# A change to a kernel

A Trainium2 kernel in Tile for eight cores. Each change is traced through the code before it is run; then its result is given, and at the end why.

## The inputs

From the reference program:

~~~python
D_MODEL = 1024
BATCH = 1
SEQ = 512
DEPTH = 2
GRID_W = 64
Q_BLOCK = 128
HEAD_DIM = 64
EPS = 1e-6
A_HEADS = 8
A_KV_HEADS = 2
A_GROUP = A_HEADS // A_KV_HEADS
A_WIDTH = A_HEADS * HEAD_DIM
A_KV_WIDTH = A_KV_HEADS * HEAD_DIM
ROPE_THETA = 10000.0
B_WIDTH = D_MODEL // 2
B_GROUPS = 8
CONV_WIDTH = 31
EVEN_IN = A_WIDTH + 2 * A_KV_WIDTH + 2 * B_WIDTH
EVEN_MIX = A_WIDTH + B_WIDTH
C_HEADS = 8
C_HEAD_DIM = D_MODEL // (2 * C_HEADS)
C_WIDTH = 2 * C_HEADS * C_HEAD_DIM
ODD_IN = 3 * C_WIDTH
REL_BUCKETS = 32
REL_MAX_DIST = 128
MOE_GROUPS = 4
MOE_PER_GROUP = 8
MOE_EXPERTS = MOE_GROUPS * MOE_PER_GROUP
MOE_TOPK = 2
MOE_HIDDEN = 512
MOE_BLOCK = 128
N_EVEN = (DEPTH + 1) // 2
N_ODD = DEPTH // 2
kernel_name = 'hybrid_gqa_conformer_diffattn_hmoe_encoder'
~~~

The reference program's inputs, by name, type and shape, before any split over the cores:

~~~text
x: bfloat16 [1, 512, 1024]
norm_mix: bfloat16 [2, 1024]
norm_ffn: bfloat16 [2, 1024]
norm_final: bfloat16 [1024]
ev_w_in: bfloat16 [1, 1024, 1792]
ev_q_norm: bfloat16 [1, 64]
ev_k_norm: bfloat16 [1, 64]
ev_conv_w: bfloat16 [1, 31, 512]
ev_conv_b: bfloat16 [1, 512]
ev_gn_g: bfloat16 [1, 512]
ev_gn_b: bfloat16 [1, 512]
ev_w_out: bfloat16 [1, 1024, 1024]
od_w_in: bfloat16 [1, 1024, 3072]
od_lam_q1: bfloat16 [1, 64]
od_lam_k1: bfloat16 [1, 64]
od_lam_q2: bfloat16 [1, 64]
od_lam_k2: bfloat16 [1, 64]
od_subln: bfloat16 [1, 128]
od_w_out: bfloat16 [1, 1024, 1024]
rel_bias: bfloat16 [32, 8]
moe_w_group: bfloat16 [2, 1024, 4]
moe_b_group: bfloat16 [2, 4]
moe_w_expert: bfloat16 [2, 1024, 32]
moe_b_expert: bfloat16 [2, 32]
moe_w1: bfloat16 [2, 32, 1024, 512]
moe_w3: bfloat16 [2, 32, 1024, 512]
moe_w2: bfloat16 [2, 32, 512, 1024]
~~~

## The kernel

This version passes the check below. Parts that the changes do not touch are left out, as marked.

~~~python
import math
import numpy as np
import concourse.bass as bass
from concourse import mybir
F32 = mybir.dt.float32
BF = mybir.dt.bfloat16
I32 = mybir.dt.int32
ALU = mybir.AluOpType
ACT = mybir.ActivationFunctionType
AX = mybir.AxisListType
ET = mybir.EngineType
GROUPS = [list(range(8))]
LAM_INIT = 0.8 - 0.6 * math.exp(-0.3)
def input_shard_spec():
    a8 = ("core_a", "core_b", "hbm")
    return {
        "rel_bias": (None, a8),
        "ev_conv_w": (None, None, a8),
        "ev_conv_b": (None, a8),
        "ev_gn_g": (None, a8),
        "ev_gn_b": (None, a8),
    }
def _bucket(rel):
    nb, max_exact = 16, 8
    ret = np.where(rel > 0, nb, 0)
    n = np.abs(rel)
    nf = np.maximum(n, 1).astype(np.float32)
    large = max_exact + (
        np.log(nf / np.float32(max_exact)) / np.float32(math.log(128 / max_exact)) * np.float32(nb - max_exact)
    ).astype(np.int32)
    large = np.minimum(large, nb - 1)
    return ret + np.where(n < max_exact, n, large)
def _constants():
# ... lines 34 to 44 left out
    cf[:, 256:288] = np.tile(64.0 * np.arange(4) + 1, 8)[None, :]
    cf[:, 288:352] = (p[:, None] % 64 == np.arange(64)[None, :]) - 1.0 / 64
    cf[:, 352:368] = np.tile(64 + 128.0 * np.arange(4), 4)[None, :]
# ... lines 48 to 65 left out
def kernel(tc, ins, outs):
    import ml_dtypes
    nc = tc.nc
    ins = {k: v[tuple(slice(None) for _ in v.shape)] for k, v in ins.items()}
    pin = [False]
    class Ordered:
        def __init__(self, eng):
            self.eng = eng
        def __getattr__(self, name):
            f = getattr(self.eng, name)
            if not pin[0] or not callable(f):
                return f
            def call(*a, **k):
                r = f(*a, **k)
                if isinstance(r, bass.BassInstruction):
                    tc.keep_in_program_order(r)
                return r
            return call
    V, S, T, P, D = (Ordered(e) for e in (nc.vector, nc.scalar, nc.tensor, nc.gpsimd, nc.sync))
# ... lines 85 to 90 left out
    bvec_d = nc.dram_tensor("bvec_scratch", [1, 1024], BF)
# ... lines 92 to 94 left out
    with contextlib.ExitStack() as es:
        cpool = es.enter_context(tc.tile_pool(name="consts", bufs=1))
        wpool = es.enter_context(tc.tile_pool(name="weights", bufs=1))
        sp = es.enter_context(tc.tile_pool(name="work", bufs=1))
        sm = es.enter_context(tc.tile_pool(name="small", bufs=1))
        s2p = es.enter_context(tc.tile_pool(name="mid", bufs=2))
        psp = es.enter_context(tc.psum_pool(name="ps", bufs=8))
        def ps(dt=F32):
            return psp.tile([128, 512 if dt == F32 else 1024], dt, tag="ps", name="ps")
        pin[0] = True
        rowa = cpool.tile([8, 128], BF, name="rowa")
        P.dma_start(out=rowa[:], in_=ins["norm_mix"][0:1].rearrange("l (k p) -> (l k) p", p=128))
        rowq = sp.tile([1, 128], BF, name="rowq")
        P.dma_start(out=rowq[:, 0:64], in_=ins["ev_q_norm"])
        P.dma_start(out=rowq[:, 64:128], in_=ins["ev_k_norm"])
        cB = cpool.tile([128, 896], BF, name="cB")
        D.dma_start(out=cB[:], in_=cb_d[:, :])
        win = ins["ev_w_in"][0].rearrange("(k p) n -> p k n", p=128)
        wz = wpool.tile([128, 8, 384], BF, tag="wz", name="wz")
        kvh = pid_sp // 4
        x = ins["x"]
        xf = sp.tile([128, 4, 1024], BF, tag="bigA", name="xf")
# ... lines 117 to 122 left out
        rope = sp.tile([128, 2, 4, 64], F32, tag="f1", name="rope")
        D.dma_start(out=rope[:].rearrange("p a c d -> p (a c d)"), in_=rope_d[:, :])
        cF = cpool.tile([128, 536], F32, name="cF")
# ... lines 126 to 128 left out
        rows = cpool.tile([36, 128], BF, name="rows")
        V.memset(rows[:], 0.0)
        cw2 = cpool.tile([16, 128], BF, name="cw2")
        V.memset(cw2[:], 0.0)
        rowp = sp.tile([1, 72], BF, name="rowp")
        rown = sp.tile([1, 1024], BF, tag="hT", name="rown")
        lamv = cpool.tile([1, 4, 64], BF, name="lamv")
        rbc = cpool.tile([32, 1], BF, name="rbc")
        ohs = sp.tile([32, 1024], BF, tag="oneT", name="ohs")
        wrb = sp.tile([128, 2, 8, 36], BF, tag="xb", name="wrb")
        P.dma_start(out=cw2[0:16, 0:64], in_=ins["ev_conv_w"][0, 0:31:2, :])
        P.dma_start(out=cw2[0:15, 64:128], in_=ins["ev_conv_w"][0, 1:31:2, :])
        P.dma_start(out=rows[33:34, 64:128], in_=ins["ev_gn_g"])
        P.dma_start(out=rows[34:35, 64:128], in_=ins["ev_gn_b"])
        P.dma_start(out=rows[35:36, 64:128], in_=ins["ev_conv_b"])
# ... lines 144 to 157 left out
        xown = sp.tile([128, 512], BF, name="xown")
        for dh in range(2):
            D.dma_start(out=xown[dh * 64:(dh + 1) * 64, :],
                        in_=x[0, bass.ds(pid_sp * 64, 64), dh * 512:(dh + 1) * 512])
        pin[0] = False
        def after(inst, *deps):
            for d in deps:
                tc.add_manual_dep(inst.ins, d.ins.name,
                                  mybir.DependencyInfo(mybir.DependencyClass.Sync, mybir.DependencyReason.DATA),
                                  reason="dma window")
        def load(which, gate=()):
            for f in which:
                after(f(), *gate)
        def moe_tiles():
            return (wpool.tile([128, 4, 8, 512], BF, tag="w1", name="w1"),
                    wpool.tile([128, 4, 8, 512], BF, tag="w3", name="w3"),
                    wpool.tile([128, 4, 4, 1024], BF, tag="w2", name="w2"))
        def moe_loads(l, tiles):
            res = []
            for t, n in zip(tiles, ("moe_w1", "moe_w3", "moe_w2")):
                res.append([
                    (lambda t=t, n=n, g=g: D.dma_start(
                        out=t[:, g],
                        in_=ins[n][l, bass.ds(pid_sp + g * 8, 1)].rearrange("o (k p) n -> p (o k) n", p=128)))
                    for g in range(4)])
            return res
        wout = wpool.tile([128, 8, 1024], BF, tag="wout", name="wout")
        wo = ins["ev_w_out"][0].rearrange("(s r p) n -> s p r n", s=2, p=64)
        moe_w = moe_tiles()
# ... lines 187 to 189 left out
        identB = cB[:, 0:128]
        identF = cF[:, 0:128]
        flip = [0]
        def evac(out, in_, scale=None):
            flip[0] ^= 1
            if flip[0]:
                if scale is None:
                    V.tensor_copy(out, in_)
                else:
                    V.tensor_scalar(out, in_, scale, None, ALU.mult)
            else:
                if scale is None:
                    S.copy(out, in_)
                else:
                    S.activation(out, in_, ACT.Copy, scale=scale)
        def rsq(ap):
            n = ap.free_size()
            mh = cF[:, 528:528 + n]
            if len(ap.shape) == 3:
                mh = mh.rearrange("p (a b) -> p a b", a=ap.shape[1])
            P.tensor_tensor(ap, ap, mh, ALU.pow)
        def rstd_of(xt):
            junk = sm.tile([128, 512], BF, name="junk")
            ss = sm.tile([128, 1], F32, name="ss")
            S.activation(junk[:], xt, ACT.Square, accum_out=ss[:])
            pq = ps()
            T.matmul(pq[:, 0:1], lhsT=cF[:, 128:256], rhs=ss[:], start=True, stop=True)
            r = sm.tile([128, 1], F32, name="rstd")
            V.tensor_scalar(r[:], pq[:, 0:1], 1e-6, None, ALU.add)
            rsq(r[:])
            return r
        def normalise(pn, pes, smes, ch):
            rse = s2p.tile([128, 1], F32, name="rse")
            V.reciprocal(rse[:], smes[ch][:])
            V.tensor_scalar(pn[:, ch, :], pes[ch][:], rse[:], None, ALU.mult)
        def transpose_p(pT, pn, kcs):
            for kc in kcs:
                px = ps(BF)
                for ch in range(4):
                    T.transpose(px[:, ch * 128:(ch + 1) * 128], pn[:, ch, kc * 128:(kc + 1) * 128], identB)
                evac(pT[:, kc, :], px[:, 0:512])
        def exchange(dst, src, **kw):
            with tc.collective(replica_groups=GROUPS, shared_outs=[dst], sems=1) as cc:
                (r,) = cc.sems
                n = cc.remote_dma_broadcast_einops(dst, src, remote_sem=r, **kw)
                cc.wait_inc(r, 16, acquire=[dst])
        def out_proj(mix, wt, xres, name, hook):
            po = ps()
            for r in range(8):
                for dh in range(2):
                    mm = T.matmul(po[dh * 64:(dh + 1) * 64, :], lhsT=mix[:, r, :],
                                  rhs=wt[:, r, dh * 512:(dh + 1) * 512], start=(r == 0), stop=(r == 7))
                    if r == 0 and dh == 0:
                        hook(mm)
            xo = sp.tile([128, 512], F32, tag=name, name=name)
            V.tensor_tensor(xo[:], po[:], xres, ALU.add)
            return xo
        def moe(l, x1, weights, name, hook):
            w1, w3, w2 = weights
            px = ps()
            for c in range(4):
                T.transpose(px[:, c * 128:(c + 1) * 128], x1[:, c * 128:(c + 1) * 128], identF)
            r = rstd_of(x1[:])
            xT = sp.tile([128, 4, 2, 2, 64], F32, tag="f2", name="xT")
            pxv = px[:].rearrange("p (c h t) -> p c h t", c=4, h=2)
            V.tensor_copy(xT[:, :, :, 0, :], pxv)
            S.copy(xT[:, :, :, 1, :], pxv)
            msg = sp.tile([128, 512], BF, tag="msg", name="msg")
            V.tensor_scalar(msg[:], x1[:], r[:], None, ALU.mult)
# ... lines 259 to 263 left out
            lg = sm.tile([128, 36], F32, name="lg")
            V.scalar_tensor_tensor(lg[:], plg[:, 0:36], r[:], gbc[:, l * 36:l * 36 + 36], ALU.mult, ALU.add)
            gm = sm.tile([128, 1], F32, name="gm")
            V.reduce_max(gm[:], lg[:, 0:4], axis=AX.X)
            oh = sm.tile([128, 4], F32, name="oh")
            V.tensor_scalar(oh[:], lg[:, 0:4], gm[:], 1.0, ALU.is_ge, ALU.subtract)
            em = sm.tile([128, 32], F32, name="em")
# ... lines 271 to 273 left out
            m8 = sm.tile([128, 8], F32, name="m8")
            V.max(m8[:], em[:])
            nm = sm.tile([128, 2], F32, name="nm")
            V.tensor_scalar(nm[:, 0:1], m8[:, 0:1], -1.0, None, ALU.mult)
            V.tensor_scalar(nm[:, 1:2], gm[:], -1.0, None, ALU.mult)
            ee = sm.tile([128, 32], F32, name="ee")
            S.activation(ee[:], em[:], ACT.Exp, bias=nm[:, 0:1])
            ge = sm.tile([128, 4], F32, name="ge")
            gs = sm.tile([128, 1], F32, name="gs")
            S.activation(ge[:], lg[:, 0:4], ACT.Exp, bias=nm[:, 1:2], accum_out=gs[:])
            ex = sm.tile([128, 32], F32, name="ex")
            den = sm.tile([128, 1], F32, name="den")
            V.scalar_tensor_tensor(ex[:], em[:], m8[:, 1:2], ee[:], ALU.is_ge, ALU.mult, accum_out=den[:])
            dg = sm.tile([128, 1], F32, name="dg")
            V.tensor_tensor(dg[:], den[:], gs[:], ALU.mult)
            rd = sm.tile([128, 1], F32, name="rd")
            V.reciprocal(rd[:], dg[:])
            gmsg = sm.tile([128, 32], BF, name="gmsg")
            V.tensor_scalar(gmsg[:], ex[:], rd[:], None, ALU.mult)
            ev = sp.tile([128, 8, 512], BF, tag="bigB", name="ev")
            gev = sm.tile([128, 8, 32], BF, name="gev")
# ... lines 295 to 297 left out
                cc.remote_dma_broadcast_einops(gev[:], gmsg[:], remote_sem=rb, repeat="R p f -> S p R f")
                cc.wait_inc(rb, 16, acquire=[gev[:]])
                cc.wait_inc(ra, 16, acquire=[ev[:]])
            gl = sm.tile([128, 8, 4], F32, name="gl")
            hk = V.tensor_copy(gl[:], gev[:].rearrange("p r (g i) -> p r g i", g=4)[:, :, :, bass.ds(pid_v, 1)]
                          .rearrange("p r g o -> p r (g o)"))
            hook(hk)
            M = sm.tile([128, 9, 4], BF, name="M")
            V.memset(M[:, 8, :], 0.0)
            V.tensor_scalar(M[:, 0:8, :], gl[:], 0.0, None, ALU.is_gt)
            gt = sm.tile([128, 8], BF, name="gt")
            with nc.allow_low_precision(reason="one nonzero term"):
                V.reduce_sum(gt[:], gl[:], axis=AX.X)
            pp = ps()
            pv = pp[:, 0:36].rearrange("p (r e) -> p r e", e=4)
# ... lines 313 to 317 left out
            rk = sm.tile([128, 9, 4], F32, name="rk")
            V.tensor_copy(rk[:], pv)
            t1 = sm.tile([128, 8, 4], F32, name="t1")
            V.scalar_tensor_tensor(t1[:], rk[:, 0:8, :], 64.0, M[:, 0:8, :], ALU.is_lt, ALU.mult)
            t2 = sm.tile([128, 8, 4], F32, name="t2")
            V.tensor_tensor(t2[:], rk[:, 0:8, :], cF[:, 256:288].rearrange("p (r e) -> p r e", e=4), ALU.add)
            t3 = sm.tile([128, 8, 4], F32, name="t3")
            V.tensor_tensor(t3[:], t1[:], t2[:], ALU.mult)
            slot = sm.tile([128, 8], F32, name="slot")
            V.reduce_sum(slot[:], t3[:], axis=AX.X)
            oneh = sp.tile([128, 8, 256], BF, tag="oneh", name="oneh")
            for R in range(8):
                V.tensor_scalar(oneh[:, R, :], cB[:, 256:512], slot[:, R:R + 1], None, ALU.is_equal)
            nr4 = sm.tile([128, 4, 4], F32, name="nr4")
            V.tensor_tensor(nr4[:], rk[:, 8, :].unsqueeze(2).to_broadcast([128, 4, 4]),
                            cF[:, 352:368].rearrange("p (e k) -> p e k", e=4), ALU.is_gt)
            nr = sm.tile([128, 4], F32, name="nr")
            V.reduce_sum(nr[:], nr4[:], axis=AX.X)
            cum = sm.tile([128, 5], F32, name="cum")
# ... lines 337 to 339 left out
            bs = sm.tile([128, 4], F32, name="bs")
            V.tensor_scalar(bs[:], cum[:, 0:4], 128.0, -63.0, ALU.mult, ALU.add)
            o1 = sm.tile([128, 8, 4], F32, name="o1")
            V.scalar_tensor_tensor(o1[:], rk[:, 0:8, :], 64.0, M[:, 0:8, :], ALU.is_ge, ALU.mult)
            o2 = sm.tile([128, 8, 4], F32, name="o2")
            V.tensor_tensor(o2[:], rk[:, 0:8, :], bs[:].unsqueeze(1).to_broadcast([128, 8, 4]), ALU.add)
            V.tensor_tensor(o2[:], o2[:], o1[:], ALU.mult)
            ovs = sm.tile([128, 8], F32, name="ovs")
            V.reduce_sum(ovs[:], o2[:], axis=AX.X)
            ej = sm.tile([1, 8, 4], F32, name="ej")
            V.tensor_tensor(ej[:], cum[0:1, 1:5].unsqueeze(1).to_broadcast([1, 8, 4]),
                            cF[0:1, 368:400].rearrange("p (j e) -> p j e", e=4), ALU.is_le)
            ejs = sm.tile([1, 9], F32, name="ejs")
            V.reduce_sum(ejs[:, 0:8], ej[:], axis=AX.X)
            V.tensor_copy(ejs[:, 8:9], cum[0:1, 4:5])
            eji = sm.tile([1, 9], I32, name="eji")
            V.tensor_copy(eji[:], ejs[:])
            def gather(oh_t, n, xg):
                for c in range(4):
                    pgs = [ps(), ps()]
                    for R in range(8):
                        for dh in range(2):
                            h = slice(dh * 64, dh * 64 + 64)
                            T.matmul(pgs[dh][:, 0:n], lhsT=ev[h, R, c * 128:(c + 1) * 128], rhs=oh_t[h, R, :],
                                     start=(R == 0), stop=(R == 7))
                    for dh in range(2):
                        k = dh * 4 + c
                        evac(xg[:, k, :], pgs[dh][:, 0:n], scale=cols[:, 16 + l * 8 + k:17 + l * 8 + k])
            xg = sp.tile([128, 8, 256], BF, tag="xg", name="xg")
            gather(oneh, 256, xg)
            oneT = sp.tile([128, 2, 512], BF, tag="oneT", name="oneT")
            gsl = sm.tile([128, 2], F32, name="gsl")
# ... lines 372 to 381 left out
            def act_pair(hT, p1, p3, n):
                for o in range(0, n, 256):
                    q = slice(o, o + 256)
                    th = s2p.tile([128, 256], F32, tag="pe0", name="th")
                    S.activation(th[:], p1[:, q], ACT.Tanh, scale=0.5)
                    sg = s2p.tile([128, 256], F32, tag="pe1", name="sg")
                    V.scalar_tensor_tensor(sg[:], th[:], 1.0, p1[:, q], ALU.add, ALU.mult)
                    V.scalar_tensor_tensor(hT[:, q], sg[:], 0.5, p3[:, q], ALU.mult, ALU.mult)
            hT = sp.tile([128, 4, 4, 64], BF, tag="hT", name="hT")
# ... lines 391 to 399 left out
            ysl = sp.tile([128, 2, 1024], BF, tag="ysl", name="ysl")
            for pr_ in range(2):
                for dh in range(2):
                    py = ps()
                    for m in range(4):
                        for q in range(2):
                            T.matmul(py[q * 64:(q + 1) * 64, :], lhsT=hT[:, pr_ * 2 + q, m, :],
                                     rhs=w2[:, pr_ * 2 + q, m, dh * 512:(dh + 1) * 512],
                                     start=(m == 0), stop=(m == 3))
                    evac(ysl[:, pr_, dh * 512:(dh + 1) * 512], py[:], scale=gsl[:, pr_:pr_ + 1])
            ysrc = sp.tile([128, 8, 512], BF, tag="bigA", name="ysrc")
            for s in range(8):
                pc_ = ps()
                for sc in range(2):
                    for dh in range(2):
                        T.matmul(pc_[dh * 64:(dh + 1) * 64, :], lhsT=oneT[:, sc, s * 64:(s + 1) * 64],
                                 rhs=ysl[:, sc, dh * 512:(dh + 1) * 512], start=(sc == 0), stop=(sc == 1))
                evac(ysrc[:, s, :], pc_[:])
            nrv = nc.values_load(eji[0:1, 8:9], min_val=0, max_val=8,
                                 skip_runtime_bounds_check_because="a core has at most 512 tokens over 4 experts")
            with tc.For_i(0, nrv, 1) as j:
                ee_ = nc.values_load(eji[0:1, bass.ds(j, 1)], engines=(ET.PE,), min_val=0, max_val=3,
                                     skip_runtime_bounds_check_because="expert index of a counted round")
                oho = sp.tile([128, 8, 128], BF, tag="oneh", name="oho")
                for R in range(8):
                    V.tensor_scalar(oho[:, R, :], cB[:, 256:384], ovs[:, R:R + 1], None, ALU.is_equal)
                V.tensor_scalar(ovs[:], ovs[:], -128.0, None, ALU.add)
                xo = sp.tile([128, 8, 128], BF, tag="xg", name="xo")
                gather(oho, 128, xo)
                ooT = sp.tile([128, 512], BF, tag="oneT", name="ooT")
# ... lines 430 to 436 left out
                gso = sm.tile([128, 1], F32, name="gso")
# ... lines 438 to 445 left out
                ho = sp.tile([128, 4, 128], BF, tag="hT", name="ho")
                act_pair(ho[:].rearrange("p m s -> p (m s)"), pht[0][:], pht[1][:], 512)
                yo = sp.tile([128, 1024], BF, tag="ysl", name="yo")
# ... lines 449 to 461 left out
            yrec = sp.tile([128, 8, 512], BF, tag="bigB", name="yrec")
# ... lines 463 to 466 left out
            x2 = sp.tile([128, 512], F32, tag=name, name=name)
            V.tensor_tensor(x2[:], psu[:], x1[:], ALU.add)
            return x2
        pin[0] = True
        pa = ps(BF)
        T.transpose(pa[:, 0:8], rowa[:], identB[0:8, 0:8])
        colA = cpool.tile([128, 8], F32, name="colA")
        V.tensor_copy(colA[:], pa[:, 0:8])
        pr = ps()
        T.matmul(pr[:, 0:128], lhsT=cB[0:1, 640:768], rhs=rowq[:], start=True, stop=True)
        gqk = cpool.tile([128, 128], F32, name="gqk")
        V.tensor_copy(gqk[:], pr[:, 0:128])
        wlo = sp.tile([128, 8, 128], BF, tag="xg", name="wlo")
        whi = sp.tile([128, 8, 320], BF, tag="oneh", name="whi")
        for k in range(8):
            S.activation(whi[:, k, 0:128], wz[:, k, 0:128], ACT.Copy, scale=colA[:, k:k + 1])
            V.scalar_tensor_tensor(wlo[:, k, :], wz[:, k, 0:128], colA[:, k:k + 1], whi[:, k, 0:128],
                                   ALU.mult, ALU.subtract)
        hT0 = sp.tile([128, 8, 512], BF, tag="bigB", name="hT0")
        for k in range(8):
            px = ps(BF)
            for ch in range(4):
                T.transpose(px[:, ch * 128:(ch + 1) * 128], xf[:, ch, k * 128:(k + 1) * 128], identB)
            if k % 3 == 2:
                S.copy(hT0[:, k, :], px[:, 0:512])
            else:
                V.tensor_copy(hT0[:, k, :], px[:, 0:512])
        V.tensor_tensor(whi[:, :, 128:192], wz[:, :, 128:192], colA[:].unsqueeze(2).to_broadcast([128, 8, 64]),
                        ALU.mult)
        rg = cpool.tile([128, 4, 2, 64], F32, tag="rg", name="rg")
        rs = cpool.tile([128, 4, 2, 64], F32, name="rs")
        for i in range(2):
            gi = gqk[:, i * 64:(i + 1) * 64]
            P.tensor_tensor(rg[:, :, i, :], rope[:, 0], gi.unsqueeze(1).to_broadcast([128, 4, 64]), ALU.mult)
            g4 = gi.rearrange("p (h s j) -> p h s j", h=2, s=2)
            r4 = rope[:, 1].rearrange("p c (h s j) -> p c h s j", h=2, s=2)
            o4 = rs[:, :, i, :].rearrange("p c (h s j) -> p c h s j", h=2, s=2)
            for s in range(2):
                for h in range(2):
                    P.tensor_tensor(o4[:, :, h, s, :], r4[:, :, h, s, :],
                                    g4[:, h, 1 - s, :].unsqueeze(1).to_broadcast([128, 4, 16]), ALU.mult)
        ss4 = sm.tile([128, 4], F32, name="ss4")
        junk4 = sp.tile([128, 1024], BF, tag="ysl", name="junk4")
        for ch in range(4):
            S.activation(junk4[:], xf[:, ch, :], ACT.Square, accum_out=ss4[:, ch:ch + 1])
        pzs = [ps(), ps()]
        for ch in range(4):
            pz, c = pzs[ch // 2], ch % 2
            for k in range(8):
                T.matmul(pz[:, c * 192:(c + 1) * 192], lhsT=hT0[:, k, ch * 128:(ch + 1) * 128],
                         rhs=whi[:, k, 0:192], start=(k == 0), stop=False)
                T.matmul(pz[:, c * 192:c * 192 + 128], lhsT=hT0[:, k, ch * 128:(ch + 1) * 128],
                         rhs=wlo[:, k, :], start=False, stop=(k == 7))
        V.tensor_tensor(whi[:, :, 192:320], wz[:, :, 192:320], colA[:].unsqueeze(2).to_broadcast([128, 8, 128]),
                        ALU.mult)
        pag = ps()
        for k in range(8):
            T.matmul(pag[:], lhsT=whi[:, k, 192:320], rhs=hT0[:, k, :], start=(k == 0), stop=(k == 7))
        rs4 = sm.tile([128, 4], F32, name="rs4")
        V.tensor_scalar(rs4[:], ss4[:], 1.0 / 1024, 1e-6, ALU.mult, ALU.add)
        ep4 = sm.tile([128, 4], F32, name="ep4")
        V.tensor_scalar(ep4[:], rs4[:], 1e-6, None, ALU.mult)
        rsq(rs4[:])
        prx = ps()
        for ch in range(4):
            T.matmul(prx[:, ch * 128:(ch + 1) * 128], lhsT=rs4[:, ch:ch + 1].to_broadcast([128, 128]), rhs=identF,
                     start=True, stop=True)
        mixs = sp.tile([128, 512], BF, tag="mixs", name="mixs")
        hp = sp.tile([128, 544], BF, name="hp")
        P.memset(hp[:], 0.0)
        qk = sp.tile([128, 4, 5, 64], BF, tag="ysl", name="qk")
        vt = sp.tile([128, 4, 64], BF, name="vt")
        zs = [pz[:, 0:384].rearrange("p (c a d) -> p c a d", c=2, a=3) for pz in pzs]
        st = []
        def rope_a(g):
            z, c0 = zs[g], g * 2
            sq = sm.tile([128, 2, 2, 64], F32, tag="sq%d" % g, name="sq")
            S.activation(sq[:], z[:, :, 0:2, :], ACT.Square)
            s2 = sm.tile([128, 2, 2], F32, tag="s2%d" % g, name="s2")
            V.reduce_sum(s2[:], sq[:], axis=AX.X)
            rq = sm.tile([128, 2, 2], F32, tag="rq%d" % g, name="rq")
            V.scalar_tensor_tensor(rq[:], s2[:], 1.0 / 64, ep4[:, c0:c0 + 2].unsqueeze(2).to_broadcast([128, 2, 2]),
                                   ALU.mult, ALU.add)
            rsq(rq[:])
            st.append((sq, rq))
        def rope_b(g):
            z, c0 = zs[g], g * 2
            ta = sm.tile([128, 2, 2, 64], F32, tag="ta%d" % g, name="ta")
            V.tensor_tensor(ta[:], z[:, :, 0:2, :], rg[:, c0:c0 + 2], ALU.mult)
            tb = st[g][0]
            for c in range(2):
                zz = z[:, c, 0:2, :].rearrange("p a (h s j) -> p (a h) s j", h=2, s=2)
                sv = rs[:, c0 + c].rearrange("p a (h s j) -> p (a h) s j", h=2, s=2)
                tv = tb[:, c].rearrange("p a (h s j) -> p (a h) s j", h=2, s=2)
                for s in range(2):
                    V.tensor_tensor(tv[:, :, s, :], zz[:, :, 1 - s, :], sv[:, :, s, :], ALU.mult)
            V.tensor_tensor(ta[:], ta[:], tb[:], ALU.add)
            return ta
        def rope_c(g, ta):
            c0 = g * 2
            V.tensor_tensor(ta[:], ta[:], st[g][1][:].unsqueeze(3).to_broadcast([128, 2, 2, 64]), ALU.mult)
            for (o, i) in ((0, 0), (2, 1)):
                S.copy(qk[:, c0:c0 + 2, o, :], ta[:, :, i, :])
            V.tensor_tensor(qk[:, c0:c0 + 2, 1:5:3, :], ta[:], qk[:, c0:c0 + 2, 0:3:2, :], ALU.subtract)
            S.copy(qk[:, c0:c0 + 2, 3, :], ta[:, :, 1, :])
        def vcopy(g):
            for c in range(2):
                S.activation(vt[:, g * 2 + c, :], zs[g][:, c, 2, :], ACT.Copy, scale=rs4[:, g * 2 + c:g * 2 + c + 1])
        qT = sp.tile([128, 3, 512], BF, tag="qkT", name="qT")
        def qk_transpose(g):
            for a in (1, 0, 2):
                m = 128 if a < 2 else 64
                px = ps(BF)
                for c in range(2):
                    T.transpose(px[0:m, c * 128:(c + 1) * 128],
                                qk[:, g * 2 + c, 2 * a:min(2 * a + 2, 5), :].rearrange("p a d -> p (a d)"), identB)
                (S.copy if a == 1 else V.tensor_copy)(qT[0:m, a, g * 256:(g + 1) * 256], px[0:m, 0:256])
        rope_a(0)
        t0_ = rope_b(0)
        rope_a(1)
        rope_c(0, t0_)
        t1_ = rope_b(1)
        vcopy(0)
        agc = sp.tile([128, 512], F32, tag="f3", name="agc")
        S.copy(agc[:], pag[:])
        rx = sp.tile([128, 512], F32, tag="f2", name="rx")
        S.copy(rx[:], prx[:])
        P.tensor_tensor(agc[:], agc[:], rx[:], ALU.mult)
        qk_transpose(0)
        rope_c(1, t1_)
        qk_transpose(1)
        thg = sp.tile([64, 512], F32, tag="f1", name="thg")
        S.activation(thg[:], agc[64:128, :], ACT.Tanh, scale=0.5)
        vcopy(1)
        pt = ps(BF)
        T.transpose(pt[:, 0:36], rows[:], identB[0:36, 0:36])
        T.transpose(pt[:, 64:80], cw2[:], identB[0:16, 0:16])
        pT = sp.tile([128, 4, 512], BF, tag="xg", name="pT")
        pn = sp.tile([128, 4, 512], BF, tag="oneh", name="pn")
        pSs = []
        for ch in range(4):
            pS = ps()
            T.matmul(pS[:], lhsT=qT[:, 0, ch * 128:(ch + 1) * 128], rhs=qT[:, 1, :], start=True, stop=False)
            T.matmul(pS[:], lhsT=qT[0:64, 0, ch * 128:(ch + 1) * 128], rhs=qT[0:64, 2, :], start=False, stop=True)
            pSs.append(pS)
        cols = cpool.tile([128, 36], F32, name="cols")
        V.tensor_copy(cols[:], pt[:, 0:36])
        wcol = cpool.tile([128, 16], F32, name="wcol")
        V.tensor_scalar(wcol[:], pt[:, 64:80], 0.5, None, ALU.mult)
        convw = cpool.tile([128, 16, 64], BF, tag="cw", name="convw")
        P.tensor_tensor(convw[:], cF[:, 288:352].unsqueeze(1).to_broadcast([128, 16, 64]),
                        wcol[:].unsqueeze(2).to_broadcast([128, 16, 64]), ALU.mult)
        gnh = cpool.tile([128, 2], F32, name="gnh")
        V.tensor_scalar(gnh[:], cols[:, 33:35], 0.5, None, ALU.mult)
        pc = ps()
        T.matmul(pc[64:128, 0:1], lhsT=cF[64:128, 288:352], rhs=cols[64:128, 35:36], start=True, stop=True)
        cbc = cpool.tile([128, 1], F32, name="cbc")
        V.tensor_copy(cbc[64:128, :], pc[64:128, 0:1])
        V.scalar_tensor_tensor(hp[0:64, 15:527], thg[:], 1.0, agc[0:64, :], ALU.add, ALU.mult)
        P.tensor_copy(hp[64:128, 14:526], hp[0:64, 15:527])
        H = slice(64, 128)
        pcv = ps()
        for j in range(16):
            T.matmul(pcv[H, :], lhsT=convw[:, j, :], rhs=hp[:, 2 * j:2 * j + 512], start=(j == 0), stop=(j == 15))
        pes, smes = [], []
        for ch in range(4):
            mx = s2p.tile([128, 1], F32, name="mx")
            V.reduce_max(mx[:], pSs[ch][:], axis=AX.X)
            nmx = s2p.tile([128, 1], F32, name="nmx")
            V.tensor_scalar(nmx[:], mx[:], -0.125, None, ALU.mult)
            pe = s2p.tile([128, 512], BF, tag="pe0", name="pe")
            sme = s2p.tile([128, 1], F32, name="sme")
            S.activation(pe[:], pSs[ch][:], ACT.Exp, bias=nmx[:], scale=0.125, accum_out=sme[:])
            pes.append(pe)
            smes.append(sme)
            if ch:
                normalise(pn, pes, smes, ch - 1)
        normalise(pn, pes, smes, 3)
        hc = sp.tile([128, 512], F32, tag="f2", name="hc")
        S.activation(hc[H, :], pcv[H, :], ACT.Identity, bias=cbc[H, :])
        sqc = sp.tile([128, 512], BF, tag="sqc", name="sqc")
        S.activation(sqc[H, :], pcv[H, :], ACT.Square, bias=cbc[H, :])
        transpose_p(pT, pn, range(0, 2))
        pvr = ps()
        for ch in range(4):
            T.matmul(pvr[:, ch:ch + 1], lhsT=sqc[H, ch * 128:(ch + 1) * 128], rhs=cB[H, 768:769], start=True, stop=True)
        rcv = sm.tile([128, 4], F32, name="rcv")
# ... lines 654 to 660 left out
        for ch in range(4):
            T.matmul(prb[H, ch * 128:(ch + 1) * 128], lhsT=rcv[:, ch:ch + 1].to_broadcast([128, 64]), rhs=identF,
                     start=True, stop=True)
        rv = sp.tile([128, 512], F32, tag="f3", name="rv")
        V.scalar_tensor_tensor(hc[H, :], hc[H, :], gnh[H, 0:1], prb[H, :], ALU.mult, ALU.mult)
        S.activation(rv[H, :], hc[H, :], ACT.Tanh, bias=gnh[H, 1:2])
        V.tensor_scalar(hc[H, :], hc[H, :], gnh[H, 1:2], None, ALU.add)
        S.copy(mixs[0:64, :], po[0:64, :])
        V.scalar_tensor_tensor(mixs[H, :], rv[H, :], 1.0, hc[H, :], ALU.add, ALU.mult)
        pin[0] = False
        gbc = cpool.tile([128, 72], F32, name="gbc")
        pr2 = ps()
        T.matmul(pr2[:, 0:72], lhsT=cB[0:1, 640:768], rhs=rowp[:], start=True, stop=True)
        V.tensor_copy(gbc[:], pr2[:, 0:72])
        wr = cpool.tile([128, 2, 8, 36], F32, name="wr")
        for l in range(2):
            P.tensor_tensor(wr[:, l], wrb[:, l],
                            cols[:, 16 + l * 8:24 + l * 8].unsqueeze(2).to_broadcast([128, 8, 36]), ALU.mult)
        bv = sp.tile([1, 1024], BF, tag="qkT", name="bv")
        for i in range(2):
            pb = ps()
            T.matmul(pb[0:1, :], lhsT=rbc[:], rhs=ohs[:, i * 512:(i + 1) * 512], start=True, stop=True)
            S.copy(bv[:, i * 512:(i + 1) * 512], pb[0:1, :])
        P.dma_start(out=bvec_d[:, :], in_=bv[:])
        lp = sm.tile([1, 2, 64], F32, name="lp")
        V.tensor_tensor(lp[:], lamv[:, 0:4:2, :], lamv[:, 1:4:2, :], ALU.mult)
        ls = sm.tile([1, 2], F32, name="ls")
        V.reduce_sum(ls[:], lp[:], axis=AX.X)
        le = sm.tile([1, 2], F32, name="le")
        S.activation(le[:], ls[:], ACT.Exp)
        nl = sm.tile([1, 1], F32, name="nl")
        V.scalar_tensor_tensor(nl[:], le[:, 1:2], -LAM_INIT, le[:, 0:1], ALU.add, ALU.subtract)
        pl = ps()
        T.matmul(pl[:, 0:1], lhsT=cF[0:1, 400:528], rhs=nl[:], start=True, stop=True)
        nlam = cpool.tile([128, 1], F32, name="nlam")
        V.tensor_copy(nlam[:], pl[:, 0:1])
        gfin = cpool.tile([128, 512], F32, tag="rg", name="gfin")
        pg = ps()
        for dh in range(2):
            T.matmul(pg[dh * 64:(dh + 1) * 64, :], lhsT=cB[0:1, 640:704],
                     rhs=rown[:, dh * 512:512 + dh * 512], start=True, stop=True)
        S.copy(gfin[:], pg[:])
        toep = cpool.tile([128, 896], BF, tag="cw", name="toep")
        bsrc = bvec_d[:, :]
        P.dma_start(out=toep[:], in_=bass.AP(bsrc.tensor, 0, [[1, 128], [1, 896]]))
        mix = sp.tile([128, 8, 64], BF, tag="mix", name="mix")
        exchange(mix[:], mixs[:].rearrange("p (s t) -> p s t", s=8), rearrange="R p S t -> S p R t")
        def w1hook(mm):
            load([l1_[3], l3_[3], l2_[0]], gate=(mm,))
        def w2hook(mm):
            load([l2_[1], l2_[2], l2_[3]]
                 + [lambda i=i: D.dma_start(out=wod[:, :, i * 128:(i + 1) * 128],
                                            in_=wodd[:, :, bass.ds(pid_sp * 128 + i * 1024, 128)]) for i in range(3)]
                 + [lambda: D.dma_start(out=wout1[:], in_=ins["od_w_out"][0].rearrange("(r p) n -> p r n", p=128))],
                 gate=(mm,))
        x1 = out_proj(mix, wout, xown[:], "x1", w1hook)
        wod = wpool.tile([128, 8, 384], BF, tag="wz", name="wod")
        wodd = ins["od_w_in"][0].rearrange("(k p) n -> p k n", p=128)
        wout1 = wpool.tile([128, 8, 1024], BF, tag="wout", name="wout1")
        x2 = moe(0, x1, moe_w, "x2", w2hook)
        moe_w1 = moe_tiles()
        m1_, m3_, m2_ = moe_loads(1, moe_w1)
        r = rstd_of(x2[:])
        xb = sp.tile([128, 512], BF, tag="xb", name="xb")
        V.tensor_scalar(xb[:], x2[:], r[:], None, ALU.mult)
        px = ps(BF)
        for c in range(4):
            T.transpose(px[:, c * 128:(c + 1) * 128], xb[:, c * 128:(c + 1) * 128], identB)
        hsrc = sp.tile([128, 4, 2, 64], BF, name="hsrc")
        V.tensor_tensor(hsrc[:], px[:, 0:512].rearrange("p (c h t) -> p c h t", c=4, h=2),
                        cols[:, 8:16].rearrange("p (h c) -> p c h", h=2).unsqueeze(3).to_broadcast([128, 4, 2, 64]),
                        ALU.mult)
        hall = sp.tile([128, 8, 512], BF, tag="bigA", name="hall")
        exchange(hall[:], hsrc[:].rearrange("p c h t -> p (c h t)"), repeat="R p f -> S p R f")
        h5 = hall[:].rearrange("p r (k t) -> p r k t", k=8)
        def wk(k, i):
            c, dh = k // 2, k % 2
            return wod[:, dh * 4 + c, i * 128:(i + 1) * 128]
        qkT = sp.tile([128, 2, 512], BF, tag="qkT", name="qkT")
# ... lines 740 to 747 left out
        vd = sp.tile([128, 4, 128], BF, name="vd")
# ... lines 749 to 755 left out
        pT = sp.tile([128, 4, 512], BF, tag="xg", name="pT1")
        pn = sp.tile([128, 4, 512], BF, tag="oneh", name="pn1")
        for ch in range(4):
            pes, rss = [], []
            pSs = [ps(), ps()]
            for c in range(2):
                h = slice(c * 64, c * 64 + 64)
                T.matmul(pSs[c][:], lhsT=qkT[h, 0, ch * 128:(ch + 1) * 128], rhs=qkT[h, 1, :], start=True, stop=False)
            for c in range(2):
                T.matmul(pSs[c][:], lhsT=cB[:, 128:256], rhs=toep[:, 384 - 128 * ch:896 - 128 * ch],
                         start=False, stop=True)
            for c in range(2):
                mx = s2p.tile([128, 1], F32, name="mx")
                V.reduce_max(mx[:], pSs[c][:], axis=AX.X)
                nmx = s2p.tile([128, 1], F32, name="nmx")
                V.tensor_scalar(nmx[:], mx[:], -0.125, None, ALU.mult)
                pe = s2p.tile([128, 512], BF, tag="pe%d" % c, name="pe")
                sme = s2p.tile([128, 1], F32, tag="sme%d" % c, name="sme")
                S.activation(pe[:], pSs[c][:], ACT.Exp, bias=nmx[:], scale=0.125, accum_out=sme[:])
                rse = s2p.tile([128, 1], F32, tag="rse%d" % c, name="rse")
                V.reciprocal(rse[:], sme[:])
                if c == 1:
                    V.tensor_tensor(rse[:], rse[:], nlam[:], ALU.mult)
                pes.append(pe)
                rss.append(rse)
            p2 = s2p.tile([128, 512], BF, name="p2")
            V.tensor_scalar(p2[:], pes[1][:], rss[1][:], None, ALU.mult)
            V.scalar_tensor_tensor(pn[:, ch, :], pes[0][:], rss[0][:], p2[:], ALU.mult, ALU.add)
        transpose_p(pT, pn, range(4))
        poo = ps()
        for ch in range(4):
# ... lines 787 to 789 left out
        sqo = sp.tile([128, 4, 128], F32, tag="f3", name="sqo")
        S.activation(sqo[:].rearrange("p c d -> p (c d)"), poo[:], ACT.Square)
        so = sm.tile([128, 4], F32, name="so")
# ... lines 793 to 795 left out
        on = sp.tile([128, 4, 128], BF, tag="sqc", name="on")
# ... lines 797 to 799 left out
        for ch in range(4):
            T.transpose(pot[:, ch * 128:(ch + 1) * 128], on[:, ch, :], identB)
        mixs1 = sp.tile([128, 512], BF, tag="mixs", name="mixs1")
        V.tensor_scalar(mixs1[:], pot[:, 0:512], cols[:, 32:33], 1.0 - LAM_INIT, ALU.mult, ALU.mult)
        mix1 = sp.tile([128, 8, 64], BF, tag="mix", name="mix1")
        exchange(mix1[:], mixs1[:].rearrange("p (s t) -> p s t", s=8), rearrange="R p S t -> S p R t")
        x3 = out_proj(mix1, wout1, x2[:], "x1", lambda mm: load([m1_[3], m3_[3], m2_[0]], gate=(mm,)))
        x4 = moe(1, x3, moe_w1, "x2", lambda mm: load(m2_[1:], gate=(mm,)))
        r = rstd_of(x4[:])
        fo = sp.tile([128, 512], BF, tag="xb", name="fo")
        V.scalar_tensor_tensor(fo[:], x4[:], r[:], gfin[:], ALU.mult, ALU.mult)
        fall = sp.tile([128, 8, 512], BF, tag="bigA", name="fall")
        exchange(fall[:], fo[:], repeat="R p f -> S p R f")
        ov = outs[0][0].rearrange("(r t) (h f) -> h t r f", t=64, h=2)
        for dh in range(2):
            D.dma_start(out=ov[dh], in_=fall[dh * 64:(dh + 1) * 64, :, :])
~~~

## The check

Each version is built for the chip and then run in the instruction-level simulator with its race detector on. The run must end, and the outputs must be finite and agree with the reference within bounds. A version can fail by a data race, a semaphore race, a deadlock, NaN or inf, wrong values, a read of memory that it has not written, or a refusal by the build. The simulator fills memory that was never written with NaN and refuses most reads of bytes that still belong to an earlier tile. Tile gives a tile its slot at its first write; tiles of one tag take their slots in the order in which the code first writes them, while other ready work may be reordered; a deadlock over slots is found when the kernel is built. The race detector takes semaphore waits and drains, with what follows from them, as order. Queue order serves between TensorE's matmuls and transposes, except in the row-tile case below; on another engine it does not order a compute instruction's write after an earlier compute instruction's read, whatever the distance. It also counts as data races, when nothing orders them, two engines on one PSUM bank and 32-partition quadrant, reads included; two matmuls from different row tiles of one tiling mode into one bank and quadrant; and two Pool instructions in which different Q7 cores both read or both write the same 16 partitions, the cores being counted from each operand's start partition. A wait on an engine's compute instruction covers its earlier compute instructions. Most reads of SBUF or PSUM bytes last written under another tensor's name are refused, padding included.

## Change 1, to the kernel above

~~~diff
--- before.py
+++ after.py
@@ -233,6 +233,12 @@
                 (r,) = cc.sems
                 n = cc.remote_dma_broadcast_einops(dst, src, remote_sem=r, **kw)
                 cc.wait_inc(r, 16, acquire=[dst])
+        def warm(n):
+            pw = ps()
+            was, pin[0] = pin[0], True
+            for _ in range(n):
+                T.matmul(pw[:], lhsT=identB, rhs=cB[:, 0:512], start=True, stop=True)
+            pin[0] = was
         def out_proj(mix, wt, xres, name, hook):
             po = ps()
             for r in range(8):
@@ -244,7 +250,7 @@
             xo = sp.tile([128, 512], F32, tag=name, name=name)
             V.tensor_tensor(xo[:], po[:], xres, ALU.add)
             return xo
-        def moe(l, x1, weights, name, hook):
+        def moe(l, x1, weights, name, hook, extra=None):
             w1, w3, w2 = weights
             px = ps()
             for c in range(4):
@@ -415,6 +421,8 @@
                         T.matmul(pc_[dh * 64:(dh + 1) * 64, :], lhsT=oneT[:, sc, s * 64:(s + 1) * 64],
                                  rhs=ysl[:, sc, dh * 512:(dh + 1) * 512], start=(sc == 0), stop=(sc == 1))
                 evac(ysrc[:, s, :], pc_[:])
+            if extra is not None:
+                extra()
             nrv = nc.values_load(eji[0:1, 8:9], min_val=0, max_val=8,
                                  skip_runtime_bounds_check_because="a core has at most 512 tokens over 4 experts")
             with tc.For_i(0, nrv, 1) as j:
@@ -482,15 +490,21 @@
             S.activation(whi[:, k, 0:128], wz[:, k, 0:128], ACT.Copy, scale=colA[:, k:k + 1])
             V.scalar_tensor_tensor(wlo[:, k, :], wz[:, k, 0:128], colA[:, k:k + 1], whi[:, k, 0:128],
                                    ALU.mult, ALU.subtract)
+        ss4 = sm.tile([128, 4], F32, name="ss4")
+        junk4 = sp.tile([128, 1024], BF, tag="ysl", name="junk4")
+        def square_x(ch):
+            S.activation(junk4[:], xf[:, ch, :], ACT.Square, accum_out=ss4[:, ch:ch + 1])
         hT0 = sp.tile([128, 8, 512], BF, tag="bigB", name="hT0")
         for k in range(8):
             px = ps(BF)
             for ch in range(4):
                 T.transpose(px[:, ch * 128:(ch + 1) * 128], xf[:, ch, k * 128:(k + 1) * 128], identB)
-            if k % 3 == 2:
+            if k == 7:
                 S.copy(hT0[:, k, :], px[:, 0:512])
             else:
                 V.tensor_copy(hT0[:, k, :], px[:, 0:512])
+            if k in (1, 3, 5):
+                square_x(k // 2)
         V.tensor_tensor(whi[:, :, 128:192], wz[:, :, 128:192], colA[:].unsqueeze(2).to_broadcast([128, 8, 64]),
                         ALU.mult)
         rg = cpool.tile([128, 4, 2, 64], F32, tag="rg", name="rg")
@@ -505,10 +519,7 @@
                 for h in range(2):
                     P.tensor_tensor(o4[:, :, h, s, :], r4[:, :, h, s, :],
                                     g4[:, h, 1 - s, :].unsqueeze(1).to_broadcast([128, 4, 16]), ALU.mult)
-        ss4 = sm.tile([128, 4], F32, name="ss4")
-        junk4 = sp.tile([128, 1024], BF, tag="ysl", name="junk4")
-        for ch in range(4):
-            S.activation(junk4[:], xf[:, ch, :], ACT.Square, accum_out=ss4[:, ch:ch + 1])
+        square_x(3)
         pzs = [ps(), ps()]
         for ch in range(4):
             pz, c = pzs[ch // 2], ch % 2
@@ -519,6 +530,9 @@
                          rhs=wlo[:, k, :], start=False, stop=(k == 7))
         V.tensor_tensor(whi[:, :, 192:320], wz[:, :, 192:320], colA[:].unsqueeze(2).to_broadcast([128, 8, 128]),
                         ALU.mult)
+        pt = ps(BF)
+        T.transpose(pt[:, 0:36], rows[:], identB[0:36, 0:36])
+        T.transpose(pt[:, 64:80], cw2[:], identB[0:16, 0:16])
         pag = ps()
         for k in range(8):
             T.matmul(pag[:], lhsT=whi[:, k, 192:320], rhs=hT0[:, k, :], start=(k == 0), stop=(k == 7))
@@ -584,6 +598,15 @@
         rope_a(0)
         t0_ = rope_b(0)
         rope_a(1)
+        cols = cpool.tile([128, 36], F32, name="cols")
+        V.tensor_copy(cols[:], pt[:, 0:36])
+        wcol = cpool.tile([128, 16], F32, name="wcol")
+        V.tensor_scalar(wcol[:], pt[:, 64:80], 0.5, None, ALU.mult)
+        convw = cpool.tile([128, 16, 64], BF, tag="cw", name="convw")
+        P.tensor_tensor(convw[:], cF[:, 288:352].unsqueeze(1).to_broadcast([128, 16, 64]),
+                        wcol[:].unsqueeze(2).to_broadcast([128, 16, 64]), ALU.mult)
+        gnh = cpool.tile([128, 2], F32, name="gnh")
+        V.tensor_scalar(gnh[:], cols[:, 33:35], 0.5, None, ALU.mult)
         rope_c(0, t0_)
         t1_ = rope_b(1)
         vcopy(0)
@@ -598,9 +621,8 @@
         thg = sp.tile([64, 512], F32, tag="f1", name="thg")
         S.activation(thg[:], agc[64:128, :], ACT.Tanh, scale=0.5)
         vcopy(1)
-        pt = ps(BF)
-        T.transpose(pt[:, 0:36], rows[:], identB[0:36, 0:36])
-        T.transpose(pt[:, 64:80], cw2[:], identB[0:16, 0:16])
+        pc = ps()
+        T.matmul(pc[64:128, 0:1], lhsT=cF[64:128, 288:352], rhs=cols[64:128, 35:36], start=True, stop=True)
         pT = sp.tile([128, 4, 512], BF, tag="xg", name="pT")
         pn = sp.tile([128, 4, 512], BF, tag="oneh", name="pn")
         pSs = []
@@ -609,25 +631,7 @@
             T.matmul(pS[:], lhsT=qT[:, 0, ch * 128:(ch + 1) * 128], rhs=qT[:, 1, :], start=True, stop=False)
             T.matmul(pS[:], lhsT=qT[0:64, 0, ch * 128:(ch + 1) * 128], rhs=qT[0:64, 2, :], start=False, stop=True)
             pSs.append(pS)
-        cols = cpool.tile([128, 36], F32, name="cols")
-        V.tensor_copy(cols[:], pt[:, 0:36])
-        wcol = cpool.tile([128, 16], F32, name="wcol")
-        V.tensor_scalar(wcol[:], pt[:, 64:80], 0.5, None, ALU.mult)
-        convw = cpool.tile([128, 16, 64], BF, tag="cw", name="convw")
-        P.tensor_tensor(convw[:], cF[:, 288:352].unsqueeze(1).to_broadcast([128, 16, 64]),
-                        wcol[:].unsqueeze(2).to_broadcast([128, 16, 64]), ALU.mult)
-        gnh = cpool.tile([128, 2], F32, name="gnh")
-        V.tensor_scalar(gnh[:], cols[:, 33:35], 0.5, None, ALU.mult)
-        pc = ps()
-        T.matmul(pc[64:128, 0:1], lhsT=cF[64:128, 288:352], rhs=cols[64:128, 35:36], start=True, stop=True)
-        cbc = cpool.tile([128, 1], F32, name="cbc")
-        V.tensor_copy(cbc[64:128, :], pc[64:128, 0:1])
-        V.scalar_tensor_tensor(hp[0:64, 15:527], thg[:], 1.0, agc[0:64, :], ALU.add, ALU.mult)
-        P.tensor_copy(hp[64:128, 14:526], hp[0:64, 15:527])
         H = slice(64, 128)
-        pcv = ps()
-        for j in range(16):
-            T.matmul(pcv[H, :], lhsT=convw[:, j, :], rhs=hp[:, 2 * j:2 * j + 512], start=(j == 0), stop=(j == 15))
         pes, smes = [], []
         for ch in range(4):
             mx = s2p.tile([128, 1], F32, name="mx")
@@ -639,7 +643,15 @@
             S.activation(pe[:], pSs[ch][:], ACT.Exp, bias=nmx[:], scale=0.125, accum_out=sme[:])
             pes.append(pe)
             smes.append(sme)
-            if ch:
+            if ch == 0:
+                cbc = cpool.tile([128, 1], F32, name="cbc")
+                V.tensor_copy(cbc[64:128, :], pc[64:128, 0:1])
+                V.scalar_tensor_tensor(hp[0:64, 15:527], thg[:], 1.0, agc[0:64, :], ALU.add, ALU.mult)
+                P.tensor_copy(hp[64:128, 14:526], hp[0:64, 15:527])
+                pcv = ps()
+                for j in range(16):
+                    T.matmul(pcv[H, :], lhsT=convw[:, j, :], rhs=hp[:, 2 * j:2 * j + 512], start=(j == 0), stop=(j == 15))
+            else:
                 normalise(pn, pes, smes, ch - 1)
         normalise(pn, pes, smes, 3)
         hc = sp.tile([128, 512], F32, tag="f2", name="hc")
@@ -667,7 +679,10 @@
         V.tensor_scalar(hc[H, :], hc[H, :], gnh[H, 1:2], None, ALU.add)
         S.copy(mixs[0:64, :], po[0:64, :])
         V.scalar_tensor_tensor(mixs[H, :], rv[H, :], 1.0, hc[H, :], ALU.add, ALU.mult)
+        warm(12)
         pin[0] = False
+        mix = sp.tile([128, 8, 64], BF, tag="mix", name="mix")
+        exchange(mix[:], mixs[:].rearrange("p (s t) -> p s t", s=8), rearrange="R p S t -> S p R t")
         gbc = cpool.tile([128, 72], F32, name="gbc")
         pr2 = ps()
         T.matmul(pr2[:, 0:72], lhsT=cB[0:1, 640:768], rhs=rowp[:], start=True, stop=True)
@@ -676,35 +691,6 @@
         for l in range(2):
             P.tensor_tensor(wr[:, l], wrb[:, l],
                             cols[:, 16 + l * 8:24 + l * 8].unsqueeze(2).to_broadcast([128, 8, 36]), ALU.mult)
-        bv = sp.tile([1, 1024], BF, tag="qkT", name="bv")
-        for i in range(2):
-            pb = ps()
-            T.matmul(pb[0:1, :], lhsT=rbc[:], rhs=ohs[:, i * 512:(i + 1) * 512], start=True, stop=True)
-            S.copy(bv[:, i * 512:(i + 1) * 512], pb[0:1, :])
-        P.dma_start(out=bvec_d[:, :], in_=bv[:])
-        lp = sm.tile([1, 2, 64], F32, name="lp")
-        V.tensor_tensor(lp[:], lamv[:, 0:4:2, :], lamv[:, 1:4:2, :], ALU.mult)
-        ls = sm.tile([1, 2], F32, name="ls")
-        V.reduce_sum(ls[:], lp[:], axis=AX.X)
-        le = sm.tile([1, 2], F32, name="le")
-        S.activation(le[:], ls[:], ACT.Exp)
-        nl = sm.tile([1, 1], F32, name="nl")
-        V.scalar_tensor_tensor(nl[:], le[:, 1:2], -LAM_INIT, le[:, 0:1], ALU.add, ALU.subtract)
-        pl = ps()
-        T.matmul(pl[:, 0:1], lhsT=cF[0:1, 400:528], rhs=nl[:], start=True, stop=True)
-        nlam = cpool.tile([128, 1], F32, name="nlam")
-        V.tensor_copy(nlam[:], pl[:, 0:1])
-        gfin = cpool.tile([128, 512], F32, tag="rg", name="gfin")
-        pg = ps()
-        for dh in range(2):
-            T.matmul(pg[dh * 64:(dh + 1) * 64, :], lhsT=cB[0:1, 640:704],
-                     rhs=rown[:, dh * 512:512 + dh * 512], start=True, stop=True)
-        S.copy(gfin[:], pg[:])
-        toep = cpool.tile([128, 896], BF, tag="cw", name="toep")
-        bsrc = bvec_d[:, :]
-        P.dma_start(out=toep[:], in_=bass.AP(bsrc.tensor, 0, [[1, 128], [1, 896]]))
-        mix = sp.tile([128, 8, 64], BF, tag="mix", name="mix")
-        exchange(mix[:], mixs[:].rearrange("p (s t) -> p s t", s=8), rearrange="R p S t -> S p R t")
         def w1hook(mm):
             load([l1_[3], l3_[3], l2_[0]], gate=(mm,))
         def w2hook(mm):
@@ -713,11 +699,41 @@
                                             in_=wodd[:, :, bass.ds(pid_sp * 128 + i * 1024, 128)]) for i in range(3)]
                  + [lambda: D.dma_start(out=wout1[:], in_=ins["od_w_out"][0].rearrange("(r p) n -> p r n", p=128))],
                  gate=(mm,))
+        late = {}
+        def late_constants():
+            bv = sp.tile([1, 1024], BF, tag="qkT", name="bv")
+            for i in range(2):
+                pb = ps()
+                T.matmul(pb[0:1, :], lhsT=rbc[:], rhs=ohs[:, i * 512:(i + 1) * 512], start=True, stop=True)
+                S.copy(bv[:, i * 512:(i + 1) * 512], pb[0:1, :])
+            P.dma_start(out=bvec_d[:, :], in_=bv[:])
+            lp = sm.tile([1, 2, 64], F32, name="lp")
+            V.tensor_tensor(lp[:], lamv[:, 0:4:2, :], lamv[:, 1:4:2, :], ALU.mult)
+            ls = sm.tile([1, 2], F32, name="ls")
+            V.reduce_sum(ls[:], lp[:], axis=AX.X)
+            le = sm.tile([1, 2], F32, name="le")
+            S.activation(le[:], ls[:], ACT.Exp)
+            nl = sm.tile([1, 1], F32, name="nl")
+            V.scalar_tensor_tensor(nl[:], le[:, 1:2], -LAM_INIT, le[:, 0:1], ALU.add, ALU.subtract)
+            pl = ps()
+            T.matmul(pl[:, 0:1], lhsT=cF[0:1, 400:528], rhs=nl[:], start=True, stop=True)
+            nlam = cpool.tile([128, 1], F32, name="nlam")
+            V.tensor_copy(nlam[:], pl[:, 0:1])
+            gfin = cpool.tile([128, 512], F32, tag="rg", name="gfin")
+            pg = ps()
+            for dh in range(2):
+                T.matmul(pg[dh * 64:(dh + 1) * 64, :], lhsT=cB[0:1, 640:704],
+                         rhs=rown[:, dh * 512:512 + dh * 512], start=True, stop=True)
+            S.copy(gfin[:], pg[:])
+            toep = cpool.tile([128, 896], BF, tag="cw", name="toep")
+            bsrc = bvec_d[:, :]
+            P.dma_start(out=toep[:], in_=bass.AP(bsrc.tensor, 0, [[1, 128], [1, 896]]))
+            late.update(toep=toep, nlam=nlam, gfin=gfin)
         x1 = out_proj(mix, wout, xown[:], "x1", w1hook)
         wod = wpool.tile([128, 8, 384], BF, tag="wz", name="wod")
         wodd = ins["od_w_in"][0].rearrange("(k p) n -> p k n", p=128)
         wout1 = wpool.tile([128, 8, 1024], BF, tag="wout", name="wout1")
-        x2 = moe(0, x1, moe_w, "x2", w2hook)
+        x2 = moe(0, x1, moe_w, "x2", w2hook, late_constants)
         moe_w1 = moe_tiles()
         m1_, m3_, m2_ = moe_loads(1, moe_w1)
         r = rstd_of(x2[:])
@@ -762,7 +778,7 @@
                 h = slice(c * 64, c * 64 + 64)
                 T.matmul(pSs[c][:], lhsT=qkT[h, 0, ch * 128:(ch + 1) * 128], rhs=qkT[h, 1, :], start=True, stop=False)
             for c in range(2):
-                T.matmul(pSs[c][:], lhsT=cB[:, 128:256], rhs=toep[:, 384 - 128 * ch:896 - 128 * ch],
+                T.matmul(pSs[c][:], lhsT=cB[:, 128:256], rhs=late["toep"][:, 384 - 128 * ch:896 - 128 * ch],
                          start=False, stop=True)
             for c in range(2):
                 mx = s2p.tile([128, 1], F32, name="mx")
@@ -775,7 +791,7 @@
                 rse = s2p.tile([128, 1], F32, tag="rse%d" % c, name="rse")
                 V.reciprocal(rse[:], sme[:])
                 if c == 1:
-                    V.tensor_tensor(rse[:], rse[:], nlam[:], ALU.mult)
+                    V.tensor_tensor(rse[:], rse[:], late["nlam"][:], ALU.mult)
                 pes.append(pe)
                 rss.append(rse)
             p2 = s2p.tile([128, 512], BF, name="p2")
@@ -807,7 +823,7 @@
         x4 = moe(1, x3, moe_w1, "x2", lambda mm: load(m2_[1:], gate=(mm,)))
         r = rstd_of(x4[:])
         fo = sp.tile([128, 512], BF, tag="xb", name="fo")
-        V.scalar_tensor_tensor(fo[:], x4[:], r[:], gfin[:], ALU.mult, ALU.mult)
+        V.scalar_tensor_tensor(fo[:], x4[:], r[:], late["gfin"][:], ALU.mult, ALU.mult)
         fall = sp.tile([128, 8, 512], BF, tag="bigA", name="fall")
         exchange(fall[:], fo[:], repeat="R p f -> S p R f")
         ov = outs[0][0].rearrange("(r t) (h f) -> h t r f", t=64, h=2)
~~~

### Trace

1. The hunks, in order.
 - `warm(n)`: a new "ps" tile `pw`, `n` pinned matmuls from `identB` and `cB[:, 0:512]`.
 - `moe` takes `extra`, and calls it after the `ysrc` loop, before `nrv`.
 - `ss4`, `junk4` (tag "ysl") move before `hT0`; the squares of chunks 0 to 2 interleave with k = 1, 3, 5, chunk 3 stays later; the `hT0` copies now go to S only at k = 7.
 - `pt` (tag "ps") and its two transposes move before `pag`.
 - `cols`, `wcol`, `convw` (tag "cw"), `gnh` move between `rope_a(1)` and `rope_c(0, t0_)`.
 - `pc` moves before the `pSs` loop; `cbc`, the `hp` writes and `pcv` move into trip ch == 0.
 - `warm(12)` ends the pinned part; the `mix` exchange moves directly after it.
 - `bv`, `lp`, `nl`, `nlam`, `gfin` (tag "rg"), `toep` (tag "cw") move into `late_constants`, run inside `moe(0, ...)`; its results are read through `late[...]`.

2. `warm`. Is each operand legal and written? `identB` is `cB[:, 0:128]`, and `cB` is filled by `D.dma_start(out=cB[:], ...)`. The output is [128, 512] F32, 2048 bytes, one bank, which the Trainium skill's PSUM page gives as the limit for one matmul. Each of the 12 has `start=True`, so each overwrites. All are TensorE writes from one full row tile, and nobody reads `pw`. Its slot is freed after the twelfth matmul.

3. Squares. `junk4` and later `qk` share "ysl" (bufs=1). `junk4` is last written by `square_x(3)`; `qk` is first written in `rope_c(0)`, later on the same pinned S order and on V. `ss4[:, 0:4]` is filled by k = 1 → 0, 3 → 1, 5 → 2 and then `square_x(3)`, all before `V.tensor_scalar(rs4[:], ss4[:], ...)`. Columns 0 to 3 are all covered.

4. `pt` earlier. Can the eight "ps" slots run out under pinned order? After the `hT0` loop, live tiles are `pz0`, `pz1`, `pt`, `pag`, `prx`: five. `qk_transpose(0)` adds three px tiles, each emptied by its copy. Before it, the code has already written `cols` and `wcol` from `pt`, `agc` from `pag` and `rx` from `prx`, so those three can be freed. `vcopy(1)` is the last read of `pz1`. Then `pc`, four `pS` and `pcv` make six. No circular demand appears here. `rows` and `cw2` are written by their memsets and DMAs near the top, some of whose lines are left out; the transposes follow all of them.

5. `cols` and the rest earlier. `convw` reads `cF` and `wcol`; `wcol` is written just above. `pc` reads `cF[64:128, ...]` and `cols[64:128, 35:36]` into partitions 64 to 127, its own bank. `cols` precedes it in the code, so a dependency is tracked.

6. Trip ch == 0. The trip runs `mx`, `nmx`, `pe`, `sme`, then `cbc`, `hp`, `pcv`. Does V wait on something that V itself must issue later? `hp[0:64, 15:527]` needs `thg` and `agc`; S issues `thg` before any Exp, and P issues the `agc` product earlier. `P.tensor_copy` then needs that V write. `pcv` needs `convw` and `hp`. Nothing points forward. At ch = 1 `normalise(0)` frees pe0's first buffer, so trip 2 can take it with bufs=2; at ch = 3 `normalise(2)` runs, then `normalise(3)` after the loop.

7. Earlier exchange. `mixs` is complete before it: `S.copy(mixs[0:64, :], ...)` and the V write to `mixs[H, :]` stand above. The semaphore is still the collective's own `(r,)`, with one wait of 16.

8. `late_constants`, name binding. `late.update(toep=..., nlam=..., gfin=...)` runs during `moe(0, ...)`; the readers `late["toep"]`, `late["nlam"]`, `late["gfin"]` are traced after it. `moe(1, ...)` passes no `extra`. No missing name.

9. `late_constants`, its own tags. `bv` takes "qkT" after `qT`, before the later `qkT`. `gfin` takes "rg" after `rg`, `toep` takes "cw" after `convw`. All earlier holders have finished their reads by then, so these destinations close.

10. `late_constants`, its sources. They were loaded at the top: `ohs = sp.tile([32, 1024], BF, tag="oneT", name="ohs")` and `rown = sp.tile([1, 1024], BF, tag="hT", name="rown")`, in pool `work` with `bufs=1`. The reads are now
 `T.matmul(pb[0:1, :], lhsT=rbc[:], rhs=ohs[:, ...])` and `rhs=rown[:, ...]`. Before the change both came ahead of `moe`. Who else takes those slots between the load and the moved read?
 In `moe(0, ...)`: `oneT = sp.tile([128, 2, 512], BF, tag="oneT", ...)` and `hT = sp.tile([128, 4, 4, 64], BF, tag="hT", ...)`. Both are used before `extra()`: the `py` matmuls read `hT[:, pr_ * 2 + q, m, :]`, and the `pc_` matmuls read `oneT[:, sc, s * 64:(s + 1) * 64]`.

11. Can the scheduler escape by hoisting the `ohs` reads? `pin[0]` is False there, so ready work may move ahead. The slot of "oneT" is freed only after every accessor of `ohs`, which includes the two `pb` matmuls. Those need `rbc`, `ohs` and a "ps" slot for `pb`. But `pb` has tag "ps", and tiles of one tag are first written in code order. From `gather` on, the code's "ps" order in `moe` is: the `gather` tiles, those in lines left out, four `py`, eight `pc_`, then `pb` (i = 0), `pb` (i = 1), `pl`, `pg`.

12. Run it by hand at s = 0, sc = 0. The first write of `pc_` is a matmul reading `oneT[:, 0, 0:64]`, so it follows a write of `oneT`. The first write of `oneT` (in lines left out, but before its printed reads) needs the single slot, held by `ohs`. `ohs` is let go after `pb` for i = 1. `pb` may first be written only after the `pc_` of s = 7. Therefore `pb` → `pc_` → `oneT` → release of `ohs` → `pb`: a closed cycle. The number of free PSUM slots, eight, does not matter.

13. The same with "hT": `py` reads `hT`; `hT` needs the slot of `rown`; `rown` is let go after the two `pg` matmuls; `pg` comes after `py` in "ps" order. A second cycle, whose `py` precedes the first one's `pc_` in "ps" order. Do the other late sources share it? `lamv` and `rbc` are in `consts` under their own names, so they are free of it. `rowp` is untagged and still read before `moe`.

14. Weighing. The reordered front part closes throughout: slots, operands and orders agree. The deferred constants leave `ohs` and `rown` alive across the first uses of `oneT` and `hT` in single-slot tags, while the tiles that would consume them queue in "ps" behind readers of those same successors. This holds on every schedule, and slot allocation would meet it at build time, before any stale read could happen. The forecast is a deadlock over slots.

Verdict before the run: it deadlocks (chance of passing: 4 in 100).

### Result

The version deadlocked.

~~~text
concourse.bass_interp.DeadlockException: Deadlock detected!
Tile yrec_1538 (needed by I-1539, InstRemoteDMABroadcastHostgenTriggerAnt from kernel.py::232) is waiting for a slot of tag 'bigB' of pool 'work' (bufs=1); all of that tag's slots are held by ev_685.
Tile oneT_843 (needed by I-855, InstTensorCopy from kernel.py::197) is waiting for a slot of tag 'oneT' (without tag= or offset=, a tile's tag is its name) of pool 'work' (bufs=1); all of that tag's slots are held by ohs_144.
Tile hT_883 (needed by I-953, InstTensorScalarPtr from kernel.py::395) is waiting for a slot of tag 'hT' (without tag= or offset=, a tile's tag is its name) of pool 'work' (bufs=1); all of that tag's slots are held by rown_141.
Tile sg_1091 (needed by I-1092, InstTensorScalarPtr from kernel.py::394) is waiting for a slot of tag 'pe1' of pool 'mid' (bufs=2); all of that tag's slots are held by sg_1021, sg_951.
If the tiles on a line above must be live at the same time, raise bufs= for their tag or give some of them another tag.
Core 0, ins I-1093, InstTensorScalarPtr from kernel.py::395 deadlocked waiting for instruction I-1092, InstTensorScalarPtr from kernel.py::394 to complete in instruction I-1093
Core 0, ins I-1162, InstTensorScalarPtr from kernel.py::394 deadlocked waiting for instruction I-1092, InstTensorScalarPtr from kernel.py::394 to start in instruction I-1162
Core 0, ins I-1163, InstTensorScalarPtr from kernel.py::395 deadlocked waiting for instruction I-1162, InstTensorScalarPtr from kernel.py::394 to complete in instruction I-1163
Core 0, ins I-1166, InstMatmult from kernel.py::412 deadlocked waiting for instruction I-953, InstTensorScalarPtr from kernel.py::395 to complete in instruction I-1166
Core 0, ins I-1167, InstMatmult from kernel.py::412 deadlocked waiting for instruction I-1023, InstTensorScalarPtr from kernel.py::395 to complete in instruction I-1167
[cut]
~~~

## Trying a fix

Steps 12 and 13 found this: oneT_843 waits on ohs_144 and hT_883 on rown_141. The yrec_1538 and sg_1091 lines follow from those two. The `extra()` call must precede both successors' first writes; moving it there needs no SBUF beyond the present slots.

~~~diff
--- before.py
+++ after.py
@@ -374,4 +374,6 @@
             xg = sp.tile([128, 8, 256], BF, tag="xg", name="xg")
             gather(oneh, 256, xg)
+            if extra is not None:
+                extra()
             oneT = sp.tile([128, 2, 512], BF, tag="oneT", name="oneT")
             gsl = sm.tile([128, 2], F32, name="gsl")
@@ -422,6 +424,4 @@
                                  rhs=ysl[:, sc, dh * 512:(dh + 1) * 512], start=(sc == 0), stop=(sc == 1))
                 evac(ysrc[:, s, :], pc_[:])
-            if extra is not None:
-                extra()
             nrv = nc.values_load(eji[0:1, 8:9], min_val=0, max_val=8,
                                  skip_runtime_bounds_check_because="a core has at most 512 tokens over 4 experts")
~~~

`pb`, `pl` and `pg` now stand in the "ps" order behind the `gather` tiles, none of which needs "oneT" or "hT", and ahead of the tiles that do. So `ohs` and `rown` can be released. The slots of `bv`, `gfin` and `toep` come from finished readers, and no byte of SBUF is added. The remaining risk is a fault in the reordered front part or the earlier exchange that the build's deadlock hid. Chance of passing: 85 in 100.

The patched version passed the check.

The run confirms that the patched version passes the check; it was not run on a chip. The patch cures the fault. It gives up only the place after the `ysrc` loop; the block stays deferred inside `moe(0, ...)`. The try's "must precede both successors' first writes" is too strong: separate tags for `ohs` and `rown` would also end the sharing, if SBUF has room, which the printed lines do not show.

## Why change 1 failed

The rule that decides the case comes from the check's text: tiles of one tag are first written in code order. With one slot per tag, a successor also waits for the last use of the holder. A read that releases the holder must therefore not queue, through a shared tag, behind a reader of that successor. Before the change the `pb` and `pg` matmuls stood ahead of `moe`, so they came first in the "ps" order and nothing in `moe` could hold them back.

On a chip. The build stops while the instructions are being ordered, so no program exists and nothing reaches a chip.

The trace in hindsight. Steps 10 to 13 decided it, and they hold: two single-slot tags, the moved reads, and the "ps" order that keeps `pb` and `pg` behind `pc_` and `py`. Step 12 rested on left-out lines for the first write of `oneT`; the message shows that the instruction waiting for that slot is I-855, a tensor copy. Step 4 took the loads of `rows` and `cw2` partly from left-out lines. The front part of the change, closed in steps 2 to 7, is unchanged in the patched version, which passed.

To carry over. When a block of reads is moved later, check each source's tag for a successor first written before the new place, and whether the moved reads must come after that successor's first write, here because the block's own tiles queue in a shared tag behind tiles whose first writes read that successor.
